# A change to a kernel

A Trainium2 kernel in raw Bass. Each change is traced through the code before it is run; then its result is given, and at the end why.

## The inputs

From the reference program:

~~~python
D_MODEL = 1024
BATCH = 1
SEQ = 1024
DEPTH = 2
DEC_BATCH = 1
DEC_SEQ = 64
PAST_LEN = 512
CHUNK = 64
QBLK = 128
N_A = DEPTH // 2
N_B = DEPTH - N_A
H_A = 8
DK_A = 64
DV_A = 2 * DK_A
QA = H_A * 2 * DK_A
H_B = 16
KV_B = 4
G_B = H_B // KV_B
DH_B = 64
D_FF = 2816
CONV_W = 3
PLE_DIM = 256
N_BUCKETS = 32
MAX_DIST = 128
EPS = 1e-6
NEG = -1e30
kernel_name = "yoco_diffattn_fox_stream_step"
_drawn_inputs = setup_inputs
def setup_inputs(seed: int = 0) -> dict:
    key = jax.random.key(seed)
    ks = jax.random.split(key, 32)
    def nrm(k, shape, scale):
        return jax.random.normal(k, shape, jnp.float32) * scale
    D = D_MODEL
    return {
        'x_prompt': nrm(ks[0], (BATCH, SEQ, D), 1.0),
        'x_sample': nrm(ks[1], (DEC_BATCH, DEC_SEQ, D), 1.0),
        'p_prompt': nrm(ks[2], (DEPTH, BATCH, SEQ, PLE_DIM), 1.0),
        'p_sample': nrm(ks[3], (DEPTH, DEC_BATCH, DEC_SEQ, PLE_DIM), 1.0),
        'cache_a_k': nrm(ks[4], (N_A, DEC_BATCH, H_A, PAST_LEN, 2 * DK_A), 1.0),
        'cache_a_v': nrm(ks[5], (N_A, DEC_BATCH, H_A, PAST_LEN, DV_A), 1.0),
        'cache_b_k': nrm(ks[6], (DEC_BATCH, KV_B, PAST_LEN, DH_B), 1.0),
        'cache_b_v': nrm(ks[7], (DEC_BATCH, KV_B, PAST_LEN, DH_B), 1.0),
        'cache_b_logf': jax.nn.log_sigmoid(nrm(ks[8], (DEC_BATCH, H_B, PAST_LEN), 1.0) + 2.0),
        'state_ffn_conv': nrm(ks[9], (DEPTH, DEC_BATCH, CONV_W - 1, 2 * D_FF), 1.0),
        'attn_norm': 1.0 + nrm(ks[10], (DEPTH, D), 0.01),
        'w_qkv_a': nrm(ks[11], (N_A, D, 3 * QA), D ** -0.5),
        'lambda_qk': nrm(ks[12], (N_A, 4, DK_A), 0.1),
        'subln_a': 1.0 + nrm(ks[13], (N_A, DV_A), 0.01),
        'w_o_a': nrm(ks[14], (N_A, H_A * DV_A, D), (H_A * DV_A) ** -0.5),
        'rel_bias': nrm(ks[15], (N_BUCKETS, H_A), 0.5),
        'kv_norm': 1.0 + nrm(ks[16], (D,), 0.01),
        'w_kvf_b': nrm(ks[17], (D, 2 * KV_B * DH_B + H_B), D ** -0.5),
        'b_f': 2.0 + nrm(ks[18], (H_B,), 0.1),
        'w_q_b': nrm(ks[19], (N_B, D, H_B * DH_B), D ** -0.5),
        'w_o_b': nrm(ks[20], (N_B, H_B * DH_B, D), (H_B * DH_B) ** -0.5),
        'ffn_norm': 1.0 + nrm(ks[21], (DEPTH, D), 0.01),
        'w_ffn_in': nrm(ks[22], (DEPTH, D, 2 * D_FF), D ** -0.5),
        'ffn_conv_w': nrm(ks[23], (DEPTH, CONV_W, 2 * D_FF), CONV_W ** -0.5),
        'ffn_conv_b': nrm(ks[24], (DEPTH, 2 * D_FF), 0.01),
        'w_ffn_out': nrm(ks[25], (DEPTH, D_FF, D), D_FF ** -0.5),
        'ple_norm': 1.0 + nrm(ks[26], (DEPTH, D), 0.01),
        'w_ple_gate': nrm(ks[27], (DEPTH, D, D), D ** -0.5),
        'w_ple_proj': nrm(ks[28], (DEPTH, PLE_DIM, D), PLE_DIM ** -0.5),
        'final_norm': 1.0 + nrm(ks[29], (D,), 0.01),
    }
def setup_inputs(seed=0):
    import zlib
    import numpy as np
    out = dict(_drawn_inputs(seed))
    spreads = {}
    factors = {'cache_b_logf': 28.199,
     'attn_norm': 4.536,
     'subln_a': 7.956,
     'kv_norm': 23.065,
     'ffn_norm': 5.054,
     'ffn_conv_b': 7.19,
     'ple_norm': 64.0,
     'final_norm': 34.438,
     'cache_a_k': 8.0,
     'cache_a_v': 8.0,
     'cache_b_k': 3.498,
     'cache_b_v': 5.118,
     'b_f': 3.295}
    for name, (base, spread) in spreads.items():
        noise = np.random.default_rng([zlib.crc32(name.encode()), seed]).standard_normal(out[name].shape)
        drawn = base * np.exp(spread * noise) if base else spread * noise
        out[name] = __import__('jax').numpy.asarray(drawn.astype(out[name].dtype))
    for name, factor in factors.items():
        out[name] = (out[name] * factor).astype(out[name].dtype)
    return out
~~~

## The kernel

This version passes the check below. Parts that the changes do not touch are left out, as marked.

~~~python
from contextlib import ExitStack
import numpy as np
import concourse.bass as bass
from concourse import mybir
F32 = mybir.dt.float32
F32R = mybir.dt.float32r
ALU = mybir.AluOpType
ACT = mybir.ActivationFunctionType
AX = mybir.AxisListType
P = 128
D = 1024
KT = D // P
# ... lines 13 to 16 left out
NFF = DFF // P
NU = 2 * NFF
# ... lines 19 to 28 left out
CHUNK = 1024
A_CHUNKS, A_JOBS = 8, 16
PAIRS = NFF - 2
F_ADDS = 6
F_CHUNKS, F_JOBS = 4 + 4 * 5 + 2, 8 + 4 * 5 * 5 + 22
U_KEPT = 12 + 3 * PAIRS
# ... lines 35 to 39 left out
def plan():
    at, c, g = {}, 0, 0
# ... lines 42 to 50 left out
        at[name] = (c, g)
# ... lines 52 to 66 left out
ADDS = {"A": 0, "F0": 24, "B": 24 + 24 * F_ADDS, "F1": 48 + 24 * F_ADDS}
GS = {"A": group_starts("A"), "B": group_starts("B")}
NG = {k: v[-1] for k, v in GS.items()}
TILES_A = 72
# ... lines 71 to 74 left out
    kind, s = AT_STEP[t]
# ... lines 76 to 86 left out
    kind, s = TOKENS[t]
# ... lines 88 to 135 left out
def program(nc, x_prompt, x_sample, p_prompt, p_sample, cache_a_k, cache_a_v, cache_b_k, cache_b_v,
# ... lines 137 to 140 left out
    at = plan()
    ctx = ExitStack()
    with ctx:
        base = (nc.sbuf_base + 63) // 64 * 64
        names = [0]
        def place(word, shape, dt=F32):
            names[0] += 1
            return nc.alloc_sbuf_tensor_at(f"t{names[0]}", shape, dt, offset=base + 4 * word).ap()
        X0, H0, W0 = 0, KT * T, 3 * KT * T
        x = place(X0, [P, KT, T])
        h_hi = place(H0, [P, KT, T], F32R)
        h_lo = place(H0 + KT * T, [P, KT, T], F32R)
# ... lines 153 to 155 left out
        C0 = W0 + 6 * CHUNK
        ident = place(C0, [P, P])
        ident_r = place(C0 + 128, [P, P], F32R)
# ... lines 159 to 192 left out
        N0 = S0 + 14944
# ... lines 194 to 218 left out
        p_a = [place(S0 + 10112, [P, 2, 1024]), place(N0, [P, 2, 1024])]
        o_raw = place(N0 + 2048, [P, T])
        o_rest = place(N0 + 2048, [P, T], F32R)
        oa_high = [place(N0 + 2048 + T + 384 * s, [P, 384], F32R) for s in range(2)]
        osq = place(N0 + 3904, [P, P])
        qkv_hi = [place(W0 + 2 * CHUNK * kind, [P, CHUNK], F32R) for kind in range(3)]
        qkv_lo = [place(W0 + 2 * CHUNK * kind + CHUNK, [P, CHUNK], F32R) for kind in range(3)]
# ... lines 226 to 238 left out
        o_top = place(C0 + 1344, [P, 2, P])
        t_hi = [place(S0 + 1536 * i, [P, 4, 384], F32R) for i in range(3)]
        t_lo = [place(S0 + 4608 + 1536 * i, [P, 4, 384], F32R) for i in range(3)]
        t_raw = [place(S0 + 4608 + 1536 * i, [P, 4, 384]) for i in range(3)]
        U0 = S0 + 9216
        ubuf = [place(U0 + 1096 * s, [P, T + 4]) for s in range(2)]
        cg = place(U0 + 2192, [P, T + 2])
# ... lines 246 to 256 stand in the diff
        ff_raw = [place(S0 + 4 * T * b, [P, 4, T]) for b in range(2)]
        def weight_slots(l):
            e = (at[f"F{l}"][0] + 2) % 2
            o = 1 - e
            words = {"A11": W0 + CHUNK * e, "A21": W0 + CHUNK * (2 + e), "S3": W0 + CHUNK * (4 + e), "S1": W0 + CHUNK * o,
                     "S4": W0 + CHUNK * (2 + o), "A12": W0 + CHUNK * (4 + o), "A22": N0, "S2": N0 + CHUNK}
# ... lines 263 to 269 stand in the diff
        gate = place(S0 + 12 * T, [P, 3, 384])
        kvtok = place(S0, [P, 4, 9, P])
        kvraw = [place(S0 + 4608 + T * s, [P, T]) for s in range(2)]
# ... lines 273 to 277 left out
        kk_lo = place(N0, [P, NK], F32R)
        ck_raw = place(N0 + 1600, [P, 4, P])
        lcat = place(N0 + 2 * T, [16, PAST + TS])
        ytok = [place(S0 + 1024 * b, [P, D]) for b in range(9)]
        Y_BANKS = (4, 5, 6, 7, 0, 1, 2)
        assert 4 * max(N0 + 4 * T, S0 + 17152 + 2 * T) + base <= nc.sbuf_usable_end, (
            4 * (N0 + 4 * T) + base, nc.sbuf_usable_end)
        ps = ctx.enter_context(nc.psum_tensor("ps", [P, 8, 512], F32))
        psf = ps[:, :, :].rearrange("p a b -> p (a b)")
        rel_dram = nc.dram_tensor("rel_rows_dram", [P, 8, RELW], F32, kind="Internal")
        oah_dram = nc.dram_tensor("out_a_high_dram", [P, KT, T], F32, kind="Internal").ap()
        oal_dram = nc.dram_tensor("out_a_low_dram", [P, KT, T], F32, kind="Internal").ap()
        kh_dram = nc.dram_tensor("keys_high_dram", [2 * P, NK], F32, kind="Internal").ap()
        kl_dram = nc.dram_tensor("keys_low_dram", [2 * P, NK], F32, kind="Internal").ap()
# ... lines 292 to 299 stand in the diff
            return ctx.enter_context(nc.semaphore(name))
        rows_loaded, consts_loaded = sem("rows_loaded"), sem("consts_loaded")
        rows_turned, rows_kept = sem("rows_turned"), sem("rows_kept")
        rel_made, rel_copied, rel_stored = sem("rel_made"), sem("rel_copied"), sem("rel_stored")
        setup_v, setup_a, setup_g = sem("setup_v"), sem("setup_a"), sem("setup_g")
        ident_loaded, tok_loaded = sem("ident_loaded"), [sem(f"tok_loaded{s}") for s in range(6)]
        x_turned, x_kept = sem("x_turned"), sem("x_kept")
        first_squared, first_added, first_summed = sem("first_squared"), sem("first_added"), sem("first_summed")
        w_loaded = [sem("w_loaded0"), sem("w_loaded1")]
        w_gained, w_high, w_high_act, w_split = sem("w_gained"), sem("w_high"), sem("w_high_act"), sem("w_split")
        gemm_done, chunk_done = sem("gemm_done"), sem("chunk_done")
        sq_done, acc_done, mean_done, rstd_done = sem("sq_done"), sem("acc_done"), sem("mean_done"), sem("rstd_done")
        sq_last = sem("sq_last")
        hn_done, hh_done, hl_done = sem("hn_done"), sem("hh_done"), sem("hl_done")
# ... lines 314 to 331 left out
        u_kept, pad_set, conv_step, sig_done = sem("u_kept"), sem("pad_set"), sem("conv_step"), sem("sig_done")
# ... lines 333 to 350 left out
        c_high, c_low = sem("c_high"), sem("c_low")
        y_turned, y_kept_v, y_kept_a = sem("y_turned"), sem("y_kept_v"), sem("y_kept_a")
# ... lines 353 to 364 stand in the diff
        blk_done, BLK_DONE = again(first_summed, 9)
        part_done, PART_DONE = again(rows_turned, 7)
        p1_kept, P1_KEPT = again(rows_kept, 7)
        sums_made, SUMS_MADE = again(rel_made, 1)
        ff_stored, FF_STORED = again(rows_loaded, 16 * 13)
        fourth_made, FOURTH_MADE = again(qkv_first[1], 16)
# ... lines 371 to 376 left out
        def norm_hn(n, j):
            return ffn_hn[j] if n in (1, 4) else hn[j % 5]
# ... lines 379 to 389 left out
        def _(sp):
# ... lines 391 to 401 left out
            def load_chunk(c, i, per, dst, src):
                if not (isinstance(i, int) and i == 0 and c < 2):
                    sp.wait_ge(w_split, reg(i, per, c - 1))
# ... lines 405 to 507 left out
            def ffn(l):
                c0, g0 = at[f"F{l}"]
# ... lines 510 to 526 left out
                                   w_ffn_out[l].rearrange("(k p) n -> p k n", p=P)[:, 4 * j:4 * j + 4, 256 * h:256 * h + 256])
                    else:
                        rows_chunk(c, 0, 0, w_ffn_out[l], 4 * j, h)
# ... lines 530 to 551 stand in the diff
                for n in range(PAIRS):
                    done = 8 * (PAIRS * l + n)
                    if n < PAIRS - 1:
                        sp.wait_ge(blk_done, BLK_DONE + done + 1)
                        load_block("A11", n + 1)
                        sp.wait_ge(blk_done, BLK_DONE + done + 3)
                        load_block("A21", n + 1)
                        sp.wait_ge(blk_done, BLK_DONE + done + 4)
                        load_block("A22", n + 1)
                        store_tile(n + 1)
                        sp.wait_ge(blk_done, BLK_DONE + done + 7)
                        load_block("A12", n + 1)
                    else:
                        sp.wait_ge(blk_done, BLK_DONE + done + 1)
                        down_chunk(0, 0)
                        sp.wait_ge(blk_done, BLK_DONE + done + 4)
# ... lines 568 to 570 left out
                        sp.wait_ge(blk_done, BLK_DONE + done + 6)
# ... lines 572 to 605 left out
            sp.wait_ge(hl_done, 24 * 4)
# ... lines 607 to 700 left out
        def _(pool):
# ... lines 702 to 718 left out
            def round_up(c, i=0, per=0):
                slot = c % 2
                by_act = sum(f_chunks - 1 for f in (f0, f1) if c > f)
                pool.tensor_tensor(w_hi[slot], w_raw[slot], zero.broadcast_to([P, CHUNK]), ALU.add).then_inc(w_high, 1)
                pool.wait_ge(w_high, reg(i, per, c + 1 - by_act))
            def take_rest(c):
                slot = c % 2
                pool.tensor_tensor(w_lo[slot][:, :], w_raw[slot][:, :], w_hi[slot][:, :].bitcast(F32),
                                   ALU.subtract).then_inc(w_split, 1)
            def weigh(c, gain):
# ... lines 729 to 734 left out
                pool.wait_ge(w_gained, c - at["K"][0] + 1)
# ... lines 736 to 742 left out
            def combine(l, k):
                made = 12 * l + 3 * k
                h11, h12, h22 = t_raw[0][:, k, :], t_raw[2][:, k, :], t_raw[1][:, k, :]
                pool.wait_ge(hl_done, 24 * (1 + 3 * l) + 20)
                pool.tensor_tensor(h11, h12, h11, ALU.subtract).then_inc(comb_made, 1)
                pool.wait_ge(comb_made, COMB_MADE + made + 1)
                pool.tensor_tensor(h12, h22, h12, ALU.subtract).then_inc(comb_made, 1)
                pool.wait_ge(comb_made, COMB_MADE + made + 2)
                pool.tensor_tensor(h22, h22, h11, ALU.subtract).then_inc(comb_made, 1)
            def pair_weights(l, n):
                c0, m = at[f"F{l}"][0], PAIRS * l + n
                S = slots[l]
                def block_rest(name, high):
                    hi, lo, raw = S[name]
                    pool.wait_ge(blk_high, BLK_HIGH + 8 * m + high)
                    pool.tensor_tensor(lo, raw, hi.bitcast(F32), ALU.subtract).then_inc(blk_split, 1)
# ... lines 759 to 764 left out
                pool.tensor_tensor(S["S3"][2], S["A11"][2], S["A21"][2], ALU.subtract).then_inc(s_made, 1)
                pool.wait_ge(s_made, S_MADE + 4 * m + 1)
                block_rest("A11", 1)
                pool.wait_ge(blk_loaded["A22"], BLK_LOADED + 16 * (m + 1))
# ... lines 769 to 775 stand in the diff
                else:
                    pool.wait_ge(w_split, c0 + 4)
# ... lines 778 to 787 left out
                pool.tensor_tensor(S["S4"][2], S["A12"][2], S["S2"][2], ALU.subtract).then_inc(s_made, 1)
# ... lines 789 to 792 left out
            def ffn_weights(l):
                c0 = at[f"F{l}"][0]
# ... lines 795 to 809 left out
            def split_qkv(kind, h):
# ... lines 811 to 813 left out
                pool.tensor_tensor(qkv_lo[kind], raw, qkv_hi[kind].bitcast(F32), ALU.subtract).then_inc(qkv_split, 1)
            def keys_rest(h, s):
# ... lines 816 to 818 left out
                pool.tensor_tensor(k_lo[:, a:a + w], k_raw[:, 0:w], k_hi[:, a:a + w].bitcast(F32), ALU.subtract).then_inc(k_low, 1)
# ... lines 820 to 822 left out
            def split_output_a(h, s):
# ... lines 824 to 835 left out
                pool.tensor_tensor(lo, o_raw[:, a:a + w], hi.bitcast(F32), ALU.subtract).then_inc(oa_split, 1)
# ... lines 837 to 902 left out
            def scale(n):
# ... lines 904 to 948 left out
        def _(pe):
# ... lines 950 to 953 left out
            def column_jobs(c, i, per, before=None, first_h=None, segments=(0, 1, 2), first_k=0):
                slot = c % 2
                if 0 in segments:
                    pe.wait_ge(w_split, reg(i, per, c + 1))
                for s in segments:
                    a, n = SEGS[s]
                    if before is not None:
                        before(s)
                    for k in range(first_k, KT):
                        if first_h is not None:
                            pe.wait_ge(hl_done, first_h + KT * s + k + 1)
                        m = three(ps[:, s, 0:n], w_hi[slot][:, 128 * k:128 * k + 128],
                                  w_lo[slot][:, 128 * k:128 * k + 128], h_hi[:, k, a:a + n], h_lo[:, k, a:a + n],
                                  k == first_k, k == KT - 1)
                    m.then_inc(gemm_done if s < 2 else chunk_done, 1)
# ... lines 969 to 985 left out
            def mean(n, s):
# ... lines 987 to 990 left out
                pe.matmul(ps[:, s, 0:w], mean_w[:, :], sq[1][:, a:a + w], start=False, stop=True,
                          skip_group_check=True).then_inc(mean_done, 1)
# ... lines 993 to 1183 left out
            def scores_b(n, m):
# ... lines 1185 to 1198 left out
                for c0 in range(0, width, 512):
                    c1 = min(c0 + 512, width)
                    out = psf[:, 1024 * m + c0:1024 * m + c1]
                    pe.matmul(out, q_both[:, m, a:b], k_twice[:, first + c0:first + c1], start=True, stop=False,
                              skip_group_check=True)
                    pe.matmul(out, q_pick[:, m, a:b], k_gates[:, first + c0:first + c1], start=False, stop=c1 < width,
                              skip_group_check=True)
                w = 128 if t < 8 else TS
                pe.matmul(psf[:, 1024 * m + width - w:1024 * m + width], ident_r[:, :], causal_r[:, P - w:P], start=False,
                          stop=True, skip_group_check=True).then_inc(s_done, 1)
            def values_b(k):
# ... lines 1210 to 1216 left out
                for b, (_, vi, r) in enumerate(groups[g]):
                    for part in (bT_hi, bT_lo):
                        mm = pe.matmul(ps[:, 6, 0:256], v_both[r:P, vi, :], part[r:P, k % 2, 256 * b:256 * b + 256],
                                       start=g == 0 and b == 0 and part is bT_hi,
                                       stop=g == len(groups) - 1 and b == len(groups[g]) - 1 and part is bT_lo,
                                       skip_group_check=True)
# ... lines 1223 to 1232 left out
            def queries_b(U, first, end):
                c = cb + U
                for e in range(first, end):
                    s, k = divmod(e, KT)
                    a, w = SEGS[s]
                    if e == 0:
                        pe.wait_ge(w_split, c + 1)
                    if k == 0:
                        pe.wait_ge(qkv_kept, 24 + 3 * U + s)
                    mm = three(ps[:, 7, 0:w], w_hi[c % 2][:, 128 * k:128 * k + 128], w_lo[c % 2][:, 128 * k:128 * k + 128],
                               h_hi[:, k, a:a + w], h_lo[:, k, a:a + w], k == 0, k == KT - 1)
                    if k == KT - 1:
                        mm.then_inc(gemm_done if s < 2 else chunk_done, 1)
            attention_a()
            project_a()
            def ffn(l):
                c0 = at[f"F{l}"][0]
                u0, a0 = U_KEPT * l, ADDS[f"F{l}"]
                h_first, h_second = h_hi[:, 0:4, :], h_hi[:, 4:8, :]
                l_first, l_second = h_lo[:, 0:4, :], h_lo[:, 4:8, :]
                S = slots[l]
                def first_up(c):
                    first_h = 24 * (1 if l == 0 else 4)
                    for s, (a, n) in enumerate(SEGS):
                        for q in range(2):
                            if s == 0:
                                pe.wait_ge(w_split, c + q + 1)
                            hi, lo = w_hi[(c + q) % 2], w_lo[(c + q) % 2]
                            for k in range(KT):
                                pe.wait_ge(hl_done, first_h + KT * s + k + 1)
# ... lines 1263 to 1270 stand in the diff
                                  S[name][1][:, 128 * k:128 * k + 128], hi[:, k, :], lo[:, k, :], start and k == 0, k == 3)
                    return m
                def pair(n):
                    m, kept = PAIRS * l + n, u0 + 12 + 3 * (n - 1)
                    pe.wait_ge(blk_split, BLK_SPLIT + 7 * m + 1)
                    pe.wait_ge(u_kept, kept + 2 if n else u0 + 10)
                    product(0, "A11", h_first[:, :, 0:384], l_first[:, :, 0:384], True).then_inc(part_done, 1)
                    if n:
                        pe.wait_ge(u_kept, kept + 3)
                    product(5, "A11", h_first[:, :, 768:T], l_first[:, :, 768:T], True).then_inc(blk_done, 1)
                    pe.wait_ge(blk_split, BLK_SPLIT + 7 * m + 2)
                    if n:
# ... lines 1283 to 1295 stand in the diff
                    pe.wait_ge(blk_split, BLK_SPLIT + 7 * m + 5)
                    product(1, "S2", t_hi[1], t_lo[1], True).then_inc(blk_done, 1)
# ... lines 1298 to 1300 left out
                    product(3, "S1", t_hi[0], t_lo[0], True).then_inc(blk_done, 1)
# ... lines 1302 to 1308 left out
                def down(j):
                    b, tiles, wide = j % 2, 4 if j < 5 else 2, 2 if j < 5 else 4
                    for job in range(24):
# ... lines 1312 to 1315 left out
                        if r == 0:
                            pe.wait_ge(w_split, c + 1)
# ... lines 1318 to 1321 left out
                        else:
# ... lines 1323 to 1327 left out
                            elif J == 4:
                                pe.wait_ge(u_kept, u0 + U_KEPT - 2)
                            elif J == 5:
                                pe.wait_ge(u_kept, u0 + U_KEPT)
# ... lines 1332 to 1339 left out
                        m.then_inc(gemm_done if r < 3 * wide - 1 else chunk_done, 1)
# ... lines 1341 to 1346 left out
                pe.wait_ge(u_kept, U_KEPT * (l + 1))
                for kind in range(2):
                    pe.transpose(ps[0:88, kind, 0:P], tail[:, 88 * kind:88 * kind + 88], ident[:, :]).then_inc(tail_turned, 1)
# ... lines 1350 to 1488 left out
        def _(act):
# ... lines 1490 to 1527 left out
            def output_kept(b):
                act.wait_ge(rstd_done, 3 * 6 + b // 3 + 1)
                act.wait_ge(y_turned, 2 * b + 2)
                act.activation(ytok[b][:, 512:1024], ps[:, Y_BANKS[(2 * b + 1) % 7], :], ACT.Copy,
                               scale=rstd_cols[:, b:b + 1]).then_inc(y_kept_a, 1)
# ... lines 1533 to 1641 left out
            def job_kept(kind, h, s):
# ... lines 1643 to 1654 left out
                else:
                    if i:
                        act.wait_ge(t_done, SLOT_A["V", i - 1] + 1)
                    act.activation(v_raw[:, 0:w], src, ACT.Copy).then_inc(v_rawed, 1)
            def cached_keys_high(h):
                i = SLOT_A["C", h]
                act.wait_ge(t_done, i + 1)
                act.activation(kc_hi, ps[:, 4 + i % 2, 0:PAST], ACT.Copy).then_inc(kc_high, 1)
# ... lines 1663 to 1671 left out
            def high_b(k):
# ... lines 1673 to 1677 left out
                act.activation(bT_hi[:, k % 2, 0:w], ps[:, 4 + k % 2, 0:w], ACT.Copy).then_inc(t_high, 1)
# ... lines 1679 to 1683 left out
            def output_top(n):
# ... lines 1685 to 1688 left out
                act.activation(o_top[r:r + 64, :, :].rearrange("p m q -> p (m q)"), ps[0:64, 6, 0:256], ACT.Copy).then_inc(o_half, 1)
# ... lines 1690 to 1692 left out
            for n in range(TILES_A + 3):
                if 2 <= n < TILES_A + 2:
# ... lines 1695 to 1697 left out
                if n < TILES_A:
# ... lines 1699 to 1702 left out
                if 2 <= n < TILES_A + 2:
                    output_scale(n - 2)
                if n < TILES_A and job_at(n) is not None:
# ... lines 1706 to 1708 left out
            def ffn(l):
                c0, g0 = at[f"F{l}"]
                u0, f0 = NU * l, NFF * l
                S = slots[l]
                def combined_high(k):
                    made = 12 * l + 3 * k
                    for i, t in enumerate((0, 2, 1)):
# ... lines 1716 to 1733 stand in the diff
                    act.activation(S[name][0], S[name][2], ACT.Copy).then_inc(blk_high, 1)
                def loaded_high(name, n):
                    act.wait_ge(blk_loaded[name], BLK_LOADED + 16 * (PAIRS * l + n + 1))
# ... lines 1737 to 1740 left out
                def last_segment(ub, bank):
                    act.activation(ub[:, 2 + 768:2 + 1024], ps[:, bank, 0:256], ACT.Copy)
                    act.activation(ub[:, 1028:1028 + TS], ps[:, bank, 256:320], ACT.Copy).then_inc(u_kept, 1)
                def sigmoid(t, unit):
# ... lines 1745 to 1753 stand in the diff
                    act.wait_ge(ff_loaded[b][k], FF_LOADED + 16 * ((3 if k < 2 or b == 0 else 2) * l + j // 2 + 1))
                    if j == 0:
                        act.wait_ge(blk_done, BLK_DONE + 8 * (PAIRS * (l + 1) - 1) + 4)
                    elif j == 1:
# ... lines 1758 to 1760 left out
                    act.activation(h_hi[:, 4 * b + k, :], ff_raw[b][:, k, :] if j else ff_first[:, k, :], ACT.Copy).then_inc(ff_high, 1)
                def kept(q, s):
                    ub, (a, w) = ubuf[q % 2], SEGS[s]
                    bank = 3 + s if q == 1 else s
                    if s == 0 and q >= 2:
                        act.wait_ge(conv_step, 3 * (u0 + q - 1))
                    elif s == 0 and l:
                        act.wait_ge(conv_step, 3 * u0)
                    if q < 2 and s < 2:
                        act.wait_ge(gemm_done, g0 + 2 * s + q + 1)
                    else:
                        wait_column_job(c0 + q, g0 + 2 * q, 0, 0, 0, s)
                    if s < 2:
                        act.activation(ub[:, 2 + a:2 + a + w], ps[:, bank, 0:w], ACT.Copy).then_inc(u_kept, 1)
                    else:
                        last_segment(ub, bank)
                def first_copied(n):
# ... lines 1778 to 1781 left out
                    act.activation(p1_sum, ps[:, 0, 0:384], ACT.Copy).then_inc(p1_kept, 1)
                def pair(n):
# ... lines 1784 to 1812 left out
                    act.activation(ubuf[0][:, 2:386], ps[:, 0, 0:384], ACT.Copy).then_inc(u_kept, 1)
                    act.wait_ge(blk_done, BLK_DONE + 8 * m + 7)
                    last_segment(ubuf[0], 5)
                kept(0, 0)
# ... lines 1817 to 1830 stand in the diff
                kept(2, 0)
                kept(2, 1)
                kept(2, 2)
                first_tap(u0 + 1, 0, 1)
                combined_high(3)
                loaded_high("A11", 0)
# ... lines 1837 to 1852 stand in the diff
                made_high("S4", 0, 4)
                sigmoid(1, u0 + 3)
# ... lines 1855 to 1858 left out
                first_tap(u0 + NU - 1, NFF - 1, 0)
                sigmoid(NFF - 1, u0 + NU - 1)
# ... lines 1861 to 1865 left out
            def ple(l, n):
                c0, g0 = at[f"P{l}"]
# ... lines 1868 to 1871 left out
                squares(n, add_done, ADDS[f"F{l}"] + 24 * (F_ADDS - 1), 3)
                act.wait_ge(add_done, ADDS[f"F{l}"] + 24 * F_ADDS)
# ... lines 1874 to 1878 left out
                for k in range(2):
                    for s, (a, w) in enumerate(SEGS):
                        act.wait_ge(p_turned, 6 * l + 3 * k + s + 1)
                        act.activation(act_hi[:, k, a:a + w], ps[:, 3 * k + s, 0:w], ACT.Copy).then_inc(p_high, 1)
# ... lines 1883 to 1885 left out
                for j in range(24):
                    half = j // 12
                    if j % 12 < 11:
                        act.wait_ge(gemm_done, g0 + 11 * half + j % 12 + 1)
# ... lines 1890 to 1892 left out
                    act.activation(pj[:, j // 3, a:a + w], ps[:, 4 + j % 4, 0:w], ACT.Copy).then_inc(pj_kept, 1)
                    high_step(n, j)
                def gate_kept(k, s):
                    w = SEGS[s][1]
                    wait_column_job(c0 + 2 + k, g0 + 22 + 2 * k, 0, 0, 0, s)
# ... lines 1898 to 1949 left out
            def store_kv(n):
                act.wait_ge(t_free, KV_TURNS[n] + 3)
                for a in range(2):
# ... lines 1953 to 1955 left out
                    stored = kv_stored if n < 3 else last_stored
# ... lines 1957 to 2040 left out
        def _(dve):
# ... lines 2042 to 2075 left out
            def normalise(n, steps=range(24)):
                st, col = n, NORMS[n]
                def low(j):
# ... lines 2079 to 2124 left out
            def first_normalised(steps):
                def low(j):
# ... lines 2127 to 2194 left out
            def tokens_kept(kind, index):
                i = SLOT_A[kind, index]
                src = ps[:, 4 + i % 2, :]
                if kind == "C":
                    dve.wait_ge(kc_high, index + 1)
                    dve.tensor_tensor(kc_lo, src, kc_hi.bitcast(F32), ALU.subtract).then_inc(kc_low, 1)
                    return
                h, s = divmod(index, 3)
                dst, stored, kept = (ktok, k_stored, ktok_kept) if kind == "K" else (v_a, v_stored, v_kept)
                dve.wait_ge(t_done, i + 1)
                if h:
                    dve.wait_ge(stored[s], stored_a(s, h))
                dve.tensor_copy(dst[:, 3 * s:3 * s + 3, :], src[:, 0:384].rearrange("p (b d) -> p b d", d=P)).then_inc(kept, 1)
            def queries_low_a(h, s):
# ... lines 2209 to 2211 left out
                dve.scalar_tensor_tensor(q_lo[:, a:a + w], ps[:, j if j < 3 else 7, 0:w], 0.125, q_hi[:, a:a + w].bitcast(F32),
                                         ALU.mult, ALU.subtract).then_inc(qkv_kept, 1)
# ... lines 2214 to 2220 left out
            def low_b(k):
# ... lines 2222 to 2224 left out
                dve.tensor_tensor(bT_lo[:, k % 2, 0:w], ps[:, 4 + k % 2, 0:w], bT_hi[:, k % 2, 0:w].bitcast(F32),
                                  ALU.subtract).then_inc(t_free, 1)
# ... lines 2227 to 2249 left out
            for n in range(TILES_A + 3):
                if n >= 3:
                    output_scaled(n - 3)
                if n < TILES_A:
                    biased(n, 0)
# ... lines 2255 to 2261 stand in the diff
                if token_at(n) is not None:
# ... lines 2263 to 2269 stand in the diff
                    queries_low_a(job[1], job[2])
                if n < 3:
                    first_normalised(range(16 + 3 * n, min(19 + 3 * n, 24)))
            def add_columns(c0, g0, n):
                between = squares_between(n, 21)
                for j in range(24):
                    a, w = SEGS[j % 3]
                    wait_column_job(c0 + j // 3, g0 + 2 * (j // 3), 0, 0, 0, j % 3)
# ... lines 2278 to 2283 left out
            def ffn(l):
                c0, g0 = at[f"F{l}"]
                u0, f0 = NU * l, NFF * l
                for s in range(2):
# ... lines 2288 to 2298 stand in the diff
                        t = (0, 2, 1)[i]
                        dve.wait_ge(comb_high, COMB_HIGH + done + i + 1)
                        dve.tensor_tensor(t_lo[t][:, k, :], t_raw[t][:, k, :], t_hi[t][:, k, :].bitcast(F32),
# ... lines 2302 to 2308 stand in the diff
                    dve.tensor_tensor(h_lo[:, 4 * b + k, :], ff_raw[b][:, k, :] if j else ff_first[:, k, :], h_hi[:, 4 * b + k, :].bitcast(F32),
                                      ALU.subtract).then_inc(ff_low, 1)
                def padded(unit, t, kind, ready, sums=0):
# ... lines 2312 to 2314 left out
                    dve.wait_ge(u_kept, U_KEPT * l + ready)
# ... lines 2316 to 2334 left out
                def gate_tile(t, unit):
                    dve.wait_ge(sig_done, f0 + t + 1)
                    dve.tensor_tensor(cg, cg, sig, ALU.mult).then_inc(gated, 1)
                    dve.wait_ge(gated, f0 + t + 1)
                    dve.wait_ge(conv_step, 3 * unit + 3)
                    dve.tensor_tensor(ffr[:, 0:TP], cg[:, 0:TP], cv[:, 0:TP], ALU.mult)
                    dve.tensor_tensor(ffr[:, TP:T], cg[:, TP + 2:T + 2], cv[:, TP + 2:T + 2],
                                      ALU.mult).then_inc(ff_made, 1)
# ... lines 2343 to 2353 left out
                def last_low(n):
# ... lines 2355 to 2358 left out
                    dve.tensor_tensor(lo, raw, hi.bitcast(F32), ALU.subtract).then_inc(sums_made, 1)
# ... lines 2360 to 2378 left out
                def add_tiles(j, jobs=range(24)):
                    for job in jobs:
                        h, r = divmod(job, 6)
                        c, g = c0 + 4 + 4 * j + h, g0 + 8 + 20 * j + 5 * h
                        if r < 5:
                            dve.wait_ge(gemm_done, g + r + 1)
# ... lines 2385 to 2387 left out
                        xs = x[:, job // 3, a:a + w]
                        dve.tensor_tensor(xs, xs, ps[:, JOB_BANKS[(24 * j + job) % 8], 0:w], ALU.add).then_inc(add_done, 1)
# ... lines 2390 to 2415 stand in the diff
                gate_tile(1, u0 + 3)
                for n in range(PAIRS):
# ... lines 2418 to 2422 left out
                add_rows(c0 + 24, g0 + 108, 0, 0, 0, squares_between(2 + 3 * l, 22), LAST_BANKS)
# ... lines 2424 to 2426 left out
            def ple(l, n):
                c0, g0 = at[f"P{l}"]
                for k in range(2):
                    for s, (a, w) in enumerate(SEGS):
                        dve.wait_ge(p_high, 6 * l + 3 * k + s + 1)
                        dve.tensor_tensor(act_lo[:, k, a:a + w], ps[:, 3 * k + s, 0:w],
                                          act_hi[:, k, a:a + w].bitcast(F32), ALU.subtract).then_inc(p_low, 1)
# ... lines 2434 to 2468 left out
            def keys_low(n):
                dve.wait_ge(kk_high, 3 * n + 2)
                for d, k0, w in ((0, 0, TP), (TP, TP + PAST, TS)):
                    dve.tensor_tensor(kk_lo[:, k0:k0 + w], kvraw[n][:, d:d + w], kk_hi[:, k0:k0 + w].bitcast(F32),
                                      ALU.subtract).then_inc(kk_low, 1)
# ... lines 2474 to 2603 left out
~~~

## The check

Each version is built for the chip and then run in the instruction-level simulator with its race detector on. The run must end, and the outputs must be finite and agree with the reference within bounds. A version can fail by a data race, a semaphore race, a deadlock, NaN or inf, wrong values, a read of memory that it has not written, or a refusal by the build. The simulator fills memory that was never written with NaN and refuses most reads of bytes that still belong to an earlier tile.

## Change 1, to the kernel above

~~~diff
--- before.py
+++ after.py
@@ -246,11 +246,12 @@
         cv = place(U0 + 2192 + 1096, [P, T + 2])
         sig = place(U0 + 2192 + 2192, [P, T + 2])
         ffr = place(U0 + 2192 + 2192, [P, T + 2])
-        t4_words = [(U0 + 3288, U0 + 3672), (U0 + 4384, U0 + 4768), (N0 + 1152, None), (N0 + 1536, None)]
-        t4_raw = [place(low, [P, 384]) for low, high in t4_words]
-        t4_lo = [place(low, [P, 384], F32R) for low, high in t4_words[:2]] + [h_lo[:, k, 384:768] for k in (2, 3)]
-        t4_hi = [place(high, [P, 384], F32R) for low, high in t4_words[:2]] + [h_hi[:, k, 384:768] for k in (2, 3)]
-        ffn_hn = [t_raw[0][:, k, :] for k in range(4)] + t4_raw + [t_raw[2][:, k, :] for k in range(4)]
+        t4_lo = [h_lo[:, k, 384:768] for k in range(4)]
+        t4_hi = [h_hi[:, k, 384:768] for k in range(4)]
+        T4_BANKS = (7, 3, 4, 1)
+        neg_r = place(C0 + 1344, [P, P], F32R)
+        hn_second = [place(word, [P, 384]) for word in (U0 + 3288, U0 + 4384, N0 + 1152, N0 + 1536)]
+        ffn_hn = [t_raw[0][:, k, :] for k in range(4)] + hn_second + [t_raw[2][:, k, :] for k in range(4)]
         ffn_hn += [t_raw[1][:, k, :] for k in range(4)] + [hn_late[j % 3] for j in range(16, 24)]
         p1_sum, u2_sum, u3_sum = [place(N0 + 2048 + 384 * i, [P, 384]) for i in range(3)]
         ff_first = place(H0 + KT * T, [P, 4, T])
@@ -263,7 +264,6 @@
             return {name: (place(word, [P, 512], F32R), place(word + 512, [P, 512], F32R), place(word + 512, [P, 512]))
                     for name, word in words.items()}
         slots = [weight_slots(l) for l in range(2)]
-        t4_sum = [t4_raw[0:3] + [place(W0 + CHUNK * ((at[f"F{l}"][0] + 3) % 2), [P, 384])] for l in range(2)]
         tail_rows = place(S0 + 8 * T, [88, 2, P])
         ptok = place(S0 + 4 * T, [P, 9, PLE])
         pj = place(S0 + 4 * T, [P, KT, T])
@@ -292,8 +292,6 @@
         ch_dram = nc.dram_tensor("gates_high_dram", [16, NK], F32, kind="Internal").ap()
         cl_dram = nc.dram_tensor("gates_low_dram", [16, NK], F32, kind="Internal").ap()
         ff_dram = nc.dram_tensor("ff_dram", [P, NFF, T], F32, kind="Internal").ap()
-        t4h_dram = nc.dram_tensor("t4_high_dram", [P, 2, 384], F32, kind="Internal").ap()
-        t4l_dram = nc.dram_tensor("t4_low_dram", [P, 2, 384], F32, kind="Internal").ap()
         oh_dram = nc.dram_tensor("out_high_dram", [P, KT, T], F32, kind="Internal").ap()
         ol_dram = nc.dram_tensor("out_low_dram", [P, KT, T], F32, kind="Internal").ap()
         def sem(name):
@@ -353,12 +351,11 @@
         y_stored = [sem(f"y_stored{s}") for s in range(4)]
         def again(signal, count):
             return signal, count
-        comb_hn, COMB_HN = again(x_turned, 18)
+        fourth_summed, FOURTH_SUMMED = again(x_turned, 18)
         comb_made, COMB_MADE = again(x_kept, 18)
         comb_high, COMB_HIGH = again(first_squared, 18)
         comb_low, COMB_LOW = again(first_added, 9)
-        comb_stored = [again(consts_loaded, 96), again(rel_copied, 1)]
-        t4_loaded, T4_LOADED = again(ident_loaded, 16)
+        neg_made, NEG_MADE = again(rel_copied, 1)
         s_made, S_MADE = again(kc_high, HA)
         blk_high, BLK_HIGH = again(kc_low, HA)
         blk_split, BLK_SPLIT = again(bias_masked, HA)
@@ -530,22 +527,11 @@
                 for kt in range(2):
                     for half in range(2):
                         columns_chunk(c0 + 2 * kt + half, 0, 0, w_ffn_in[l], P * kt + DFF * half)
-                def store_fourth(k):
-                    sp.wait_ge(comb_low, COMB_LOW + 16 * l + 4 * k + 4)
-                    sp.dma_start(t4h_dram[:, k, :], t4_hi[k].bitcast(F32)).then_inc(comb_stored[k][0], 16)
-                    sp.dma_start(t4l_dram[:, k, :], t4_lo[k].bitcast(F32)).then_inc(comb_stored[k][0], 16)
                 sp.wait_ge(hl_done, 24 * (1 + 3 * l) + 24)
                 load_block("A22", 0)
-                store_fourth(0)
-                store_fourth(1)
                 sp.wait_ge(chunk_done, c0 + 3)
                 load_block("A11", 0)
                 load_block("A21", 0)
-                sp.wait_ge(gemm_done, g0 + 8)
-                for stored, before in comb_stored:
-                    sp.wait_ge(stored, before + 32 * (l + 1))
-                sp.dma_start(h_hi[:, 0:2, 384:768].bitcast(F32), t4h_dram).then_inc(t4_loaded, 16)
-                sp.dma_start(h_lo[:, 0:2, 384:768].bitcast(F32), t4l_dram).then_inc(t4_loaded, 16)
                 sp.wait_ge(chunk_done, c0 + 4)
                 load_block("A12", 0)
                 store_tile(0)
@@ -769,7 +755,7 @@
                 if n:
                     pool.wait_ge(blk_done, BLK_DONE + 8 * (m - 1) + 5)
                 else:
-                    pool.wait_ge(comb_hn, COMB_HN + 4 * (l + 1))
+                    pool.wait_ge(hl_done, 24 * (1 + 3 * l) + 24)
                 pool.tensor_tensor(S["S2"][2], S["A22"][2], S["S3"][2], ALU.subtract).then_inc(s_made, 1)
                 if n:
                     pool.wait_ge(blk_done, BLK_DONE + 8 * (m - 1) + 6)
@@ -1263,8 +1249,20 @@
                                 m = three(ps[:, 3 * q + s, 0:n], hi[:, 128 * k:128 * k + 128], lo[:, 128 * k:128 * k + 128],
                                           h_hi[:, k, a:a + n], h_lo[:, k, a:a + n], k == 0, k == KT - 1)
                             m.then_inc(gemm_done if s < 2 else chunk_done, 1)
-                    for q in (2, 3):
-                        column_jobs(c + q, 0, 0, lambda s, q=q: pe.wait_ge(u_kept, u0 + ((1, 2, 5)[s] if q == 2 else 7 + s)))
+                    column_jobs(c + 2, 0, 0, lambda s: pe.wait_ge(u_kept, u0 + (1, 2, 5)[s]))
+                    column_jobs(c + 3, 0, 0, lambda s: pe.wait_ge(u_kept, u0 + 7 + s), segments=(0, 1))
+                    pe.wait_ge(neg_made, NEG_MADE + l + 1)
+                    sum_fourth(0)
+                    sum_fourth(1)
+                    column_jobs(c + 3, 0, 0, lambda s: pe.wait_ge(u_kept, u0 + 7 + s), segments=(2,))
+                    sum_fourth(2)
+                def sum_fourth(k):
+                    pe.wait_ge(comb_low, COMB_LOW + 16 * l + 3 * k + 3)
+                    out = ps[:, T4_BANKS[k], 0:384]
+                    pe.matmul(out, ident_r, h_hi[:, 4 + k, 0:384], start=True, stop=False, skip_group_check=True)
+                    pe.matmul(out, ident_r, h_lo[:, 4 + k, 0:384], start=False, stop=False, skip_group_check=True)
+                    pe.matmul(out, neg_r, t_hi[1][:, k, :], start=False, stop=False, skip_group_check=True)
+                    pe.matmul(out, neg_r, t_lo[1][:, k, :], start=False, stop=True, skip_group_check=True).then_inc(fourth_summed, 1)
                 def product(bank, name, hi, lo, start):
                     for k in range(4):
                         m = three(ps[:, bank, 0:hi.shape[2]], S[name][0][:, 128 * k:128 * k + 128],
@@ -1283,13 +1281,12 @@
                         pe.wait_ge(sums_made, SUMS_MADE + 6 * (m - 1) + 3)
                     else:
                         pe.wait_ge(u_kept, u0 + 12)
-                        pe.wait_ge(comb_low, COMB_LOW + 16 * l + 14)
+                        sum_fourth(3)
                     product(2, "S3", t_hi[2], t_lo[2], True).then_inc(blk_done, 1)
                     pe.wait_ge(blk_split, BLK_SPLIT + 7 * m + 3)
                     product(6, "A21", h_first[:, :, 768:T], l_first[:, :, 768:T], True).then_inc(blk_done, 1)
                     pe.wait_ge(blk_split, BLK_SPLIT + 7 * m + 4)
                     if n == 0:
-                        pe.wait_ge(t4_loaded, T4_LOADED + 32 * (l + 1))
                         pe.wait_ge(comb_low, COMB_LOW + 16 * (l + 1))
                     product(4, "A22", h_first[:, :, 384:768], l_first[:, :, 384:768], True)
                     product(6, "A22", h_second[:, :, 768:T], l_second[:, :, 768:T], False).then_inc(blk_done, 1)
@@ -1716,18 +1713,13 @@
                         act.wait_ge(comb_made, COMB_MADE + made + i + 1)
                         act.activation(t_hi[t][:, k, :], t_raw[t][:, k, :], ACT.Copy).then_inc(comb_high, 1)
                 def fourth_high(k):
-                    act.wait_ge(comb_hn, COMB_HN + 4 * l + k + 1)
-                    if k >= 2:
-                        act.wait_ge(gemm_done, g0 + 8)
-                    act.activation(t4_hi[k], t4_sum[l][k], ACT.Copy).then_inc(fourth_made, 1)
+                    act.wait_ge(fourth_summed, FOURTH_SUMMED + 4 * l + k + 1)
+                    act.activation(t4_hi[k], ps[:, T4_BANKS[k], 0:384], ACT.Copy).then_inc(fourth_made, 1)
                 def first_tap(unit, t, kind):
                     n = t + NFF * kind
                     act.wait_ge(pad_done, unit + 1)
                     if t:
                         act.wait_ge(ff_made, f0 + t)
-                    elif kind:
-                        stored, before = comb_stored[0]
-                        act.wait_ge(stored, before + 32 * (l + 1))
                     act.activation((cg, cv)[kind], ubuf[kind][:, 2:T + 4], ACT.Identity, scale=conv_c[l][:, n + 88:n + 89],
                                    bias=conv_c[l][:, n + 132:n + 133]).then_inc(conv_step, 1)
                 def block_high(name):
@@ -1745,9 +1737,6 @@
                     act.wait_ge(conv_step, 3 * unit + 3)
                     if t:
                         act.wait_ge(ff_stored, FF_STORED + 16 * (f0 + t))
-                    else:
-                        stored, before = comb_stored[1]
-                        act.wait_ge(stored, before + 32 * (l + 1))
                     act.activation(sig, cg, ACT.Sigmoid).then_inc(sig_done, 1)
                 def tile_high(j, k):
                     b = j % 2
@@ -1817,14 +1806,13 @@
                 kept(0, 1)
                 kept(1, 0)
                 kept(1, 1)
+                act.activation(neg_r, ident, ACT.Copy, scale=-1.0).then_inc(neg_made, 1)
                 weights_high(c0 + 2, 0)
                 combined_high(0)
                 kept(0, 2)
-                fourth_high(0)
                 first_tap(u0, 0, 0)
                 combined_high(1)
                 weights_high(c0 + 3, 0)
-                fourth_high(1)
                 kept(1, 2)
                 combined_high(2)
                 act.preload_act_table_set("sigmoid_and_others")
@@ -1837,16 +1825,17 @@
                 loaded_high("A21", 0)
                 made_high("S3", 0, 1)
                 kept(3, 0)
-                fourth_high(2)
-                fourth_high(3)
+                fourth_high(0)
+                fourth_high(1)
                 kept(3, 1)
                 sigmoid(0, u0 + 1)
                 loaded_high("A22", 0)
                 kept(3, 2)
-                act.wait_ge(comb_low, COMB_LOW + 16 * (l + 1))
+                fourth_high(2)
                 made_high("S2", 0, 2)
                 made_high("S1", 0, 3)
                 first_tap(u0 + 2, 1, 0)
+                fourth_high(3)
                 first_copied(0)
                 loaded_high("A12", 0)
                 first_tap(u0 + 3, 1, 1)
@@ -2255,7 +2244,7 @@
                     biased(n, 1)
                     maximum_a(n, 0)
                     maximum_a(n, 1)
-                    if n % 9 != 5:
+                    if n % 9 not in (3, 4, 5, 6):
                         difference(n)
                 if 2 <= n < TILES_A + 2:
                     output_kept(n - 2)
@@ -2263,7 +2252,7 @@
                     tokens_kept(*token_at(n))
                 if n >= 3:
                     output_turned(n - 3)
-                if n < TILES_A and n % 9 == 5:
+                if n < TILES_A and n % 9 in (3, 4, 5, 6):
                     difference(n)
                 job = job_at(n) if n < TILES_A else None
                 if job is not None and job[0] == "Q":
@@ -2288,11 +2277,6 @@
                     dve.memset(ubuf[s][:, 0:2], 0.0).then_inc(pad_set, 1)
                 dve.wait_ge(pad_set, 2 * (l + 1))
                 n0 = 1 + 3 * l
-                def combined_fourth(k):
-                    dve.wait_ge(comb_made, COMB_MADE + 12 * l + 3 * k + 3)
-                    if k == 3:
-                        dve.wait_ge(w_split, c0 + 4)
-                    dve.tensor_tensor(t4_sum[l][k], t4_raw[k], t_raw[1][:, k, :], ALU.subtract).then_inc(comb_hn, 1)
                 def combined_low(k, steps=(0, 1, 2)):
                     done = 12 * l + 3 * k
                     for i in steps:
@@ -2302,7 +2286,7 @@
                                           ALU.subtract).then_inc(comb_low, 1)
                 def fourth_low(k):
                     dve.wait_ge(fourth_made, FOURTH_MADE + 4 * l + k + 1)
-                    dve.tensor_tensor(t4_lo[k], t4_sum[l][k], t4_hi[k].bitcast(F32), ALU.subtract).then_inc(comb_low, 1)
+                    dve.tensor_tensor(t4_lo[k], ps[:, T4_BANKS[k], 0:384], t4_hi[k].bitcast(F32), ALU.subtract).then_inc(comb_low, 1)
                 def tile_low(j, k):
                     b = j % 2
                     dve.wait_ge(ff_high, f0 + 4 * j + k + 1)
@@ -2390,26 +2374,22 @@
                         if job % 6 == 3 and (j < 4 or job < 12):
                             tile_low(j + 1, h)
                 dve.wait_ge(hl_done, 24 * n0 + 24)
-                combined_fourth(0)
                 combined_low(0, (0, 1))
                 padded(u0, 0, 0, 5)
                 combined_low(0, (2,))
-                fourth_low(0)
                 tapped(u0, 0, 0)
-                combined_fourth(1)
                 combined_low(1)
-                fourth_low(1)
                 padded(u0 + 1, 0, 1, 6)
-                combined_fourth(2)
                 combined_low(2)
                 tapped(u0 + 1, 0, 1)
-                combined_fourth(3)
                 combined_low(3)
+                fourth_low(0)
+                fourth_low(1)
+                gate_tile(0, u0 + 1)
                 fourth_low(2)
-                fourth_low(3)
-                gate_tile(0, u0 + 1)
                 padded(u0 + 2, 1, 0, 9)
                 tapped(u0 + 2, 1, 0)
+                fourth_low(3)
                 padded(u0 + 3, 1, 1, 12)
                 last_low(0)
                 tapped(u0 + 3, 1, 1)
~~~

### Trace

1. Hunks in the diff's order.
- Buffers: `t4_lo`/`t4_hi` become columns 384:768 of `h_lo`/`h_hi` for k 0..3. `T4_BANKS = (7, 3, 4, 1)`; `neg_r` is placed at C0+1344, the words of `o_top`; `hn_second` takes the old `t4_raw` words.
- `t4_sum` and both DRAM buffers go.
- Semaphores: `fourth_summed` on `x_turned` (base 18), `neg_made` on `rel_copied` (base 1).
- SP: stores and reloads of the fourth sum go.
- Pool: S2 for n=0 waits `hl_done` instead of `comb_hn`.
- PE: `sum_fourth` is added and chunk c+3 is split into segments (0,1) and (2,). Pair 0 loses two waits.
- ACT: `fourth_high` reads PSUM. Three waits go, `neg_r` is written, calls move.
- DVE attention: `difference(n)` moves later for n%9 in 3, 4, 6.
- DVE ffn: `combined_fourth` goes and the `fourth_low` calls move.

2. Is the algebra kept? `combine` leaves t_raw[1] = h22 - (h12 - h11). The old fourth sum was `t4_raw[k]` minus that, and `t4_raw[k]` held segment 0 of tile 4+k. The new sum is ident·(h_hi+h_lo)[4+k, 0:384] plus neg·(t_hi[1]+t_lo[1]). Same value, up to the rounding of the splits. Shapes are [128,128] by [128,384] in F32R, 1536 bytes in one bank. First `start=True`, last `stop=True`, one group per bank.

3. `comb_low` counts. DVE now runs combined_low(0) to 3, (1) to 6, (2) to 9, (3) to 12, then fourth_low 0..3 to 16. `sum_fourth(k)` waits 16l+3k+3, giving 3, 6, 9, 12. Step i=2 handles t=1 last in each k, so t_lo[1][k] is written; its high half is implied by DVE's `comb_high` wait. The S3 product needs all of t_lo[2]: 12 covers it, so losing the wait for 14 is closed. With l=1 the base is 16 and the counts repeat.

4. Are banks free at each sum? `u_kept` order: kept(0,0)=1, (0,1)=2, (1,0)=3, (1,1)=4, (0,2)=5, (1,2)=6, (2,*)=7..9, (3,*)=10..12. q=1 uses banks 3, 4, 5; q=2 and q=3 use 0, 1, 2. sum 1 in bank 3 and sum 2 in bank 4 follow a wait for u0+8 or more, so those banks have been read. sum 3 in bank 1 follows `u_kept, u0 + 12`, after kept(3,1). Bank 7's earlier use precedes the norm: its results feed x, whose `hl_done` the PE waited on in `first_up`. No printed first_up or column job uses bank 7.

5. Are the sums read before reuse? Pair 0 writes banks 0, 5, then sum 3 in bank 1, then 2, 6, 4. Bank 4 holds sum 2, and `pe.wait_ge(comb_low, COMB_LOW + 16 * (l + 1))` stands directly before product(4). Banks 1 and 3 are written later still. ACT reads a sum after `fourth_summed`, and DVE after `fourth_made`, so the two never share a bank at once.

6. Could t4_hi overwrite columns still streaming? Chunk c+3, segment 1 reads h[:, k, 384:768]. PE then issues sum 0, and `fourth_high(0)` waits for its increment. The Trainium skill's TensorE page states that matmuls start and complete in program order, so segment 1 is finished. Segment 2 reads 768 and up, and the sums read tiles 4..7 at 0:384; neither meets tiles 0..3 at 384:768. fourth_low writes follow `fourth_made`. Product A22 reads the result only after comb_low 16.

7. Split of c+3: segments (0,1) wait `w_split` and give two `gemm_done`; segment 2 gives one `chunk_done`. The total by the end is still g0+8 and c0+4. The high and low parts of its slot, which PE reads, are not reused between, since SP waits `chunk_done, c0 + 4` before A12.

8. Former scratch. S2 hi is N0+1024..1535 and raw is N0+1536..2047, over hn_second[2] and [3]. Pool waits `hl_done` for all 24 lows, each of which follows its high, so both readers are done. ACT writes S2 high after `s_made`. The removed ACT wait also protected `t4_sum[3]` in chunk c0+3's raw slot, S1's place; that tile is gone and the pool still waits `w_split, c0 + 4`. cv and sig cover hn_second[0] and [1]. first_tap waits `pad_done`, which DVE raises after its own `hl_done` wait, and sigmoid follows `conv_step`. The DMA waits removed there guarded only the removed stores.

9. `neg_r`: ACT copies `ident` with scale -1.0, writes F32R, and raises rel_copied to 2 for l=0 and 3 for l=1; PE waits 2 and 3. o_top overlaps, but belongs to phase B between the two ffns. Its B reads end before the projection that F1's norm needs is complete. F0's PE reads precede B's writes through many waits. Other occupants of C0+1344 are in omitted lines. The earlier increment of `rel_copied` belongs to setup; its old reuse had the same base of 1.

10. `x_turned`: the base is 18 and PE adds 4 per layer. ACT waits 19..22, then 23..26. No `comb_hn` user is left in the printed lines.

11. Deadlock walk. PE's sum 0 and 1 need comb_low 6, which needs combined_high(1), before kept(1,2) on ACT, and tapped(u0), fed by first_tap(u0) before that. Sum 2 needs 9: combined_high(2) precedes kept(2,0). DVE's combined_low(3) needs first_tap(u0+1) and combined_high(3), both before kept(3,0). ACT's fourth_high(0) and (1) need PE only to sum 1. kept(3,2) needs segment 2, whose u0+9 is already given. fourth_high(2) needs sum 2. DVE's gate_tile(0) needs sigmoid(0), before fourth_high(2).
ACT first_tap(u0+2) needs ff_made from gate_tile(0) and padded(u0+2) after fourth_low(2), whose fourth_high(2) ACT has issued. fourth_high(3) needs sum 3, which needs u0+12 and blk_split 2, fed by S3 high before kept(3,0). fourth_low(3) follows tapped(u0+2), which depends on nothing later. No cycle.

12. `difference(n)` for n%9 of 3, 4, 6 now follows output_kept(n-2), token work and output_turned(n-3), as for 5. Would those waits depend on difference(n)? The output waits concern tiles two or more back. `tokens_kept` waits `t_done`, `kc_high` or stores, and PE's order around it is omitted, as is the body of `difference`. No printed line forms a cycle or makes a shared count order-sensitive.

13. Forecast: the riskiest new access is fourth_high(0) overwriting h columns 384:768 in place. It is closed by `act.wait_ge(fourth_summed, ...)` together with in-order matmuls. The remaining doubts are the unseen neighbours of C0+1344 and the attention reorder. A pass is expected.

Verdict before the run: it passes the check (chance of passing: 80 in 100).

### Result

The version failed with a data race.

~~~text
RaceCondition: Single-core race (core 0)
WRITE(t112_160) without proper synchronization with prior op READ(t115_163) which is Pool instruction #145, but this WRITE is only synchronized with Pool instructions through #143.
Prior Instruction I-1846 :  PL TensorTensor wait:S[x_kept]>=20 out=[dt.float32@t116_164_set:[[1536, 128], [1, 384]]] in=[dt.float32@t116_164_set:[[1536, 128], [1, 384]], dt.float32@t115_163_set:[[1536, 128], [1, 384]]] op=AluOpType.subtract  update:S[x_kept]++1
Current Instruction I-32300 : DVE TensorTensor wait:S[first_squared]>=19 out=[dt.float32r@t112_160_set:[[1536, 128], [1, 384]]] in=[dt.float32@t115_163_set:[[1536, 128], [1, 384]], dt.float32@t109_157_set:[[1536, 128], [1, 384]]] op=AluOpType.subtract  update:S[first_added]++1
~~~

## Trying a fix

In F0, Pool's third `combine(0)` subtraction waits `x_kept` (`comb_made`) at 18 + 2 = 20, reads `t_raw[0]` (t115) and updates `t_raw[1]` (t116). DVE's first `combined_low(0)` step writes `t_lo[0]` (t112), which has `t_raw[0]`'s words, after waiting `first_squared` (`comb_high`) at 19. ACT raised that after `comb_made` 19, Pool's first subtraction. DVE may therefore overwrite h11 while Pool's third subtraction reads it. The removed `combined_fourth(k)` had waited for `comb_made` at 3k+3 immediately before the lows, incidentally supplying that order for every k and both layers. DVE must again wait for the third subtraction. Placing the wait in `combined_low` covers all calls and delays neither ACT's high part nor Pool. Steps 1 and 2 write tiles whose last Pool access ACT's waits already cover.

~~~diff
--- before.py
+++ after.py
@@ -2280,4 +2280,5 @@
                 def combined_low(k, steps=(0, 1, 2)):
                     done = 12 * l + 3 * k
+                    dve.wait_ge(comb_made, COMB_MADE + done + 3)
                     for i in steps:
                         t = (0, 2, 1)[i]
~~~

The wait asks for 21, 24, 27 and 30 in F0 and twelve more in F1, so each third subtraction has finished reading `t_raw[0]` before `t_lo[0]` is written. The same counts stood at the same places in DVE's order before the change, so no new deadlock or count is expected. Remaining risks are faults this one hid: the words of `neg_r`, bank 7, and the moved `difference(n)`, whose neighbours are partly left out. Chance of passing: 84 in 100.

The patched version passed the check.

The run confirms that the added wait closes the reported race and that no second fault followed. The patched version was not run on a chip. It cures the fault and gives up only DVE's freedom to write the low parts before Pool's third subtraction; the fourth sum stays on PE. In `combined_low(0, (2,))` the wait repeats a count already reached. No printed line shows another place to mend.

## Why change 1 failed

A write must be ordered after every pending read of the same bytes by another engine, not only after the value that it consumes. The rule comes from the message. Before the change, the wait inside `combined_fourth(k)` protected these lines. The Trainium skill's page "Trainium Architecture — The Big Picture" calls unsynced concurrent access a real hazard, so a chip is exposed too: Pool could subtract the low part instead of `h11`.

The trace in hindsight. Step 3 counted `comb_low` rightly but stopped short: it asked only whether the low parts were written in time for PE, and never who still reads the bytes under `t_lo[0]`. On this race, step 13 is where the trace became false: it named the unseen neighbours of C0+1344 and the attention reorder as the remaining doubts and expected a pass, while this race stood in printed lines. Step 1 recorded that `combined_fourth` goes, but no step listed the wait that left with it: `dve.wait_ge(comb_made, COMB_MADE + 12 * l + 3 * k + 3)`.

The check that was missing compares the placements of `t_lo` and `t_raw`, both at `S0 + 4608 + 1536 * i`, and then sets each release by `combined_high` against the last use of that tile in `combine`.

Step 1 miscounted ACT: besides the `comb_hn` wait that `fourth_high` replaces, four waits go, not three, namely `gemm_done`, the two on `comb_stored` and `comb_low`.

To carry over. When a removed block carried a semaphore wait, check each later access on that engine, and on engines that were ordered through it. Between different engines, the waits that remain, directly or through other engines, must order each write after the last reads and writes of the old bytes, and each read after the write of its value.
